# A change to a kernel

A Trainium2 kernel in Tile. Each change is traced through the code before it is run; then its result is given, and at the end why.

## The inputs

From the reference program:

~~~python
D_MODEL = 1024
BATCH = 1
SEQ = 256
DEPTH = 1
GRID_W = 64
D_MIX = D_MODEL
HEAD_DIM = 64
N_Q_HEADS = 8
N_KV_HEADS = 2
GQA_GROUP = N_Q_HEADS // N_KV_HEADS
ATTN_W = N_Q_HEADS * HEAD_DIM
KV_W = N_KV_HEADS * HEAD_DIM
LRU_W = D_MIX - ATTN_W
LRU_BLOCKS = 8
LRU_BW = LRU_W // LRU_BLOCKS
LRU_C = 8.0
CONV_W = 4
CONV_PAD_L = 2
ROPE_THETA = 10000.0
ROPE_HALF = HEAD_DIM // 2
Q_BLOCK = 128
N_EXPERTS = 32
TOP_K = 4
D_FF = D_MODEL
SWIGLU_ALPHA = 1.702
SWIGLU_LIMIT = 7.0
MOE_BLOCK = 256
NORM_EPS = 1e-5
IN_W = ATTN_W + 2 * KV_W + 2 * LRU_W
kernel_name = 'hybrid_attn_rglru_moe_encoder'
_drawn_inputs = setup_inputs
def setup_inputs(seed: int = 0) -> dict:
    key = jax.random.key(seed)
    ks = jax.random.split(key, 32)
    f32 = jnp.float32
    L = DEPTH
    def nrm(k, shape, fan_in):
        return jax.random.normal(k, shape, f32) * (fan_in ** -0.5)
    def gain(k, shape):
        return 1.0 + 0.05 * jax.random.normal(k, shape, f32)
    def bias(k, shape, s=0.01):
        return s * jax.random.normal(k, shape, f32)
    u = jax.random.uniform(ks[10], (L, 2, LRU_W), f32, minval=0.9, maxval=0.999)
    sgm = u ** (1.0 / LRU_C)
    lru_lam = jnp.log(sgm) - jnp.log1p(-sgm)
    return {
        'x': jax.random.normal(ks[0], (BATCH, SEQ, D_MODEL), f32),
        'norm1_g': gain(ks[1], (L, D_MODEL)),
        'w_in': nrm(ks[2], (L, D_MODEL, IN_W), D_MODEL),
        'q_norm_g': gain(ks[3], (L, HEAD_DIM)),
        'k_norm_g': gain(ks[4], (L, HEAD_DIM)),
        'conv_w': nrm(ks[5], (L, CONV_W, LRU_W), CONV_W),
        'conv_b': bias(ks[6], (L, LRU_W)),
        'lru_wa': nrm(ks[7], (L, 2, LRU_BLOCKS, LRU_BW, LRU_BW), LRU_BW),
        'lru_ba': bias(ks[8], (L, 2, LRU_W), 0.1),
        'lru_wi': nrm(ks[9], (L, 2, LRU_BLOCKS, LRU_BW, LRU_BW), LRU_BW),
        'lru_bi': bias(ks[11], (L, 2, LRU_W), 0.1),
        'lru_lam': lru_lam,
        'attn_out_g': gain(ks[12], (L, ATTN_W)),
        'lru_out_g': gain(ks[13], (L, LRU_W)),
        'w_out': nrm(ks[14], (L, D_MIX, D_MODEL), D_MIX),
        'norm2_g': gain(ks[15], (L, D_MODEL)),
        'w_router': nrm(ks[16], (L, D_MODEL, N_EXPERTS), D_MODEL),
        'b_router': bias(ks[17], (L, N_EXPERTS)),
        'w_gate': nrm(ks[18], (L, N_EXPERTS, D_MODEL, D_FF), D_MODEL),
        'b_gate': bias(ks[19], (L, N_EXPERTS, D_FF)),
        'w_up': nrm(ks[20], (L, N_EXPERTS, D_MODEL, D_FF), D_MODEL),
        'b_up': bias(ks[21], (L, N_EXPERTS, D_FF)),
        'w_down': nrm(ks[22], (L, N_EXPERTS, D_FF, D_MODEL), D_FF),
        'b_down': bias(ks[23], (L, N_EXPERTS, D_MODEL)),
        'final_g': gain(ks[24], (D_MODEL,)),
    }
def setup_inputs(seed=0):
    import zlib
    import numpy as np
    out = dict(_drawn_inputs(seed))
    spreads = {}
    factors = {'b_gate': 8.0, 'b_up': 23.963, 'b_down': 8.0}
    for name, (base, spread) in spreads.items():
        noise = np.random.default_rng([zlib.crc32(name.encode()), seed]).standard_normal(out[name].shape)
        drawn = base * np.exp(spread * noise) if base else spread * noise
        out[name] = __import__('jax').numpy.asarray(drawn.astype(out[name].dtype))
    for name, factor in factors.items():
        out[name] = (out[name] * factor).astype(out[name].dtype)
    return out
~~~

## The kernel

This version passes the check below. Parts that the changes do not touch are left out, as marked.

~~~python
import math
from contextlib import ExitStack
import numpy as np
import concourse.bass as bass
import concourse.tile as tile
from concourse import mybir
from concourse.masks import make_identity
F32 = mybir.dt.float32
BF = mybir.dt.bfloat16
I32 = mybir.dt.int32
F32R = mybir.dt.float32r
AF = mybir.ActivationFunctionType
OP = mybir.AluOpType
# ... lines 14 to 16 left out
D = 1024
T = 256
NT = T // 128
KC = D // 128
# ... lines 21 to 24 left out
LC = LW // 128
E = 32
# ... lines 27 to 29 left out
GRID_W = 64
# ... lines 31 to 33 left out
def rope_table():
# ... lines 35 to 37 left out
    pos = np.stack([tok // GRID_W, tok % GRID_W], 1).astype(np.float32)
    ang = (pos[:, :, None] * inv[None, None, :].astype(np.float32)).astype(np.float32)
# ... lines 40 to 45 left out
def packs(a):
# ... lines 47 to 51 left out
    wr = np.asarray(a["w_router"])[0].reshape(KC, 128, E).transpose(1, 0, 2).reshape(128, -1)
    br = np.broadcast_to(np.asarray(a["b_router"]).reshape(1, E), (128, E))
    return {"pack_a": np.ascontiguousarray(cols),
            "pack_b": np.ascontiguousarray(np.concatenate([rope] + heads + lru, 1)),
            "pack_c": np.ascontiguousarray(np.concatenate([wr, br], 1))}
def bc(ap, shape):
    return ap.to_broadcast(shape)
def body(ctx, tc, A, out):
    nc = tc.nc
# ... lines 61 to 66 stand in the diff
    prm = cst.tile([128, NCOL], F32, name="prm")
    nc.sync.dma_start(prm, A["pack_a"])
    x1 = cst.tile([128, NT, D], F32, name="x1")
    x_d = A["x"][0].rearrange("(t p) d -> p t d", p=128)
    for t in range(NT):
        nc.sync.dma_start(x1[:, t, :], x_d[:, t, :])
    w_in_d = A["w_in"][0].rearrange("(k p) n -> p k n", p=128)
    wi = {}
    def load_w_in(i, parts=1):
        wi[i] = slot([128, KC, 256])
        n = KC // parts
        for j in range(parts):
# ... lines 79 to 87 stand in the diff
    make_identity(nc, ident)
    eps = cst.tile([128, 1], F32, name="eps")
# ... lines 90 to 102 stand in the diff
                        base=0, channel_multiplier=-1)
        G.iota(iota, pattern=[[1, 256]], base=1, channel_multiplier=0, allow_small_or_imprecise_dtypes=True)
        G.tensor_tensor(e4, ident[0:96, 0:32], ident[0:96, 32:64], OP.add)
        G.tensor_tensor(emask, e4, ident[0:96, 64:96], OP.add)
        G.tensor_tensor(wr, wr, bc(pcols("norm2_g", KC)[:, :, None], [128, KC, E]), OP.mult)
    pos = cst.tile([128, NT, E], F32, name="pos")
    gates = cst.tile([128, NT, E], F32, name="gates")
    cnti = cst.tile([1, E], I32, name="cnti")
# ... lines 111 to 114 left out
    def rsqrt(pool, ss, n, scale, eps):
        v = pool.tile([128, n], F32, name=f"rs_v{n}")
        y = pool.tile([128, n], F32, name=f"rs_y{n}", bufs=4 if n < 20 else 1)
        q = pool.tile([128, n], F32, name=f"rs_q{n}")
        V.tensor_scalar(v, ss, scale, eps, op0=OP.mult, op1=OP.add)
        yi = y.bitcast(I32)
        V.tensor_scalar(yi, v.bitcast(I32), 1, None, op0=OP.logical_shift_right)
# ... lines 122 to 124 left out
            V.scalar_tensor_tensor(q, q, -0.5, v, op0=OP.mult, op1=OP.mult)
            V.scalar_tensor_tensor(y, q, 1.5, y, op0=OP.add, op1=OP.mult)
        return y
    w_out_d = A["w_out"][0].rearrange("(c k p) n -> c p k n", k=2, p=128)
    srcs = [A[n][0].rearrange("e (c k p) n -> e c p k n", k=2, p=128) for n in ("w_gate", "w_up", "w_down")]
    plan = [("o", 0, c) for c in (0, 1, 2, 3)] + [(m, e, c) for e in range(E) for m in range(3) for c in range(4)]
    loaded = {}
    def prefetch(n):
# ... lines 133 to 139 stand in the diff
            prefetch(1)
        return [loaded.pop((m, e, c)) for c in range(4)]
    gs = cst.tile([128, NT, 1], F32, name="gs")
    psum = {}
    g = locals()
    front(tc, ctx, A, g)
    experts(tc, A, out, g)
def front(tc, outer, A, g):
    nc = tc.nc
    V, S, G, PE = nc.vector, nc.scalar, nc.gpsimd, nc.tensor
    cst, slot, x1, wi = g["cst"], g["slot"], g["x1"], g["wi"]
    ident, ones = g["ident"], g["ones"]
    pcol, pcols, rsqrt = g["pcol"], g["pcols"], g["rsqrt"]
    prefetch, weights = g["prefetch"], g["weights"]
    load_w_in, A = g["load_w_in"], g["A"]
# ... lines 155 to 162 stand in the diff
            return pp.tile(shape, dt, name="ps", tag="ps")
        pw = ps([128, 128])
        for _ in range(14):
            PE.transpose(pw, ident, ident)
        pkb = fr.tile([128, 384 + 4 * LC * 64], F32, name="pkb")
        nc.sync.dma_start(pkb, A["pack_b"])
        rope = pkb[:, 0:256].rearrange("p (t c d) -> p t c d", t=NT, c=2)
        qkg = pkb[:, 256:384].rearrange("p (u d) -> p u d", u=2)
        wg = pkb[:, 384:].rearrange("p (k d c j) -> p k d c j", k=2, d=2, c=LC)
        load_w_in(2)
        load_w_in(0)
        ss1 = fr.tile([128, NT], F32, name="ss1")
        xT = slot([128, KC, T])
        xH = slot([128, KC, T], F32R)
        xL = slot([128, KC, T], F32R)
        S.activation(ss1, ones[:, 0:NT], AF.Square)
        lam = pcols("lru_lam", 8)
        cc = fr.tile([128, 8], F32, name="cc")
        cch = fr.tile([128, 8], F32, name="cch")
        e1 = fr.tile([128, 8], F32, name="e1")
        e2 = fr.tile([128, 8], F32, name="e2")
        e3 = fr.tile([128, 8], F32, name="e3")
        S.activation(e1, lam, AF.Abs)
        S.activation(e1, e1, AF.Exp, scale=-1.0)
        V.tensor_scalar(e2, e1, 2.0, None, op0=OP.add)
# ... lines 188 to 194 left out
        for t in range(NT):
            S.activation(scr[:, t, :], x1[:, t, :], AF.Square, accum_out=ss1[:, t:t + 1])
        xu = fr.tile([128, LC, 260], F32, name="xu", tag="xu")
        xc = fr.tile([128, LC, T], F32, name="xc", tag="xc")
        G.memset(xu[:, :, 0:2], 0.0)
        G.memset(xu[:, :, 258:260], 0.0)
        def x_trans(t):
            r = []
            for kg in range(2):
                p = ps([128, 4, 128])
                for k in range(4):
                    kk = kg * 4 + k
                    PE.transpose(p[:, k, :], x1[:, t, kk * 128:(kk + 1) * 128], ident)
# ... lines 208 to 211 left out
        for i, p in enumerate(px):
            t, kg = i // 2, i % 2
            qd = (slice(None), slice(kg * 4, kg * 4 + 4), slice(t * 128, (t + 1) * 128))
            V.tensor_tensor(xT[qd], p, bc(pcols("norm1_g", 4, kg * 4)[:, :, None], [128, 4, 128]), OP.mult)
            S.activation(xH[qd], xT[qd], AF.Copy)
            G.tensor_tensor(xL[qd], xT[qd], xH[qd].bitcast(F32), OP.subtract)
        rstd1 = rsqrt(fr, ss1, NT, 1.0 / D, 1e-5)
# ... lines 219 to 222 left out
        V.tensor_scalar(e2, lam, 0.0, 4.0, op0=OP.min, op1=OP.mult)
        V.tensor_tensor(cc, e3, e2, OP.add)
        V.tensor_scalar(cch, cc, 0.5, None, op0=OP.mult)
        hb = fr.tile([128, 16], F32, name="hb")
        V.tensor_scalar(hb, pcols("lru_ba", 16), 0.5, None, op0=OP.mult)
        rbc = fr.tile([128, T], F32, name="rbc")
        wh, wl = {}, {}
        def split_high(i, eng=None):
            wh[i] = slot([128, KC, 256], F32R)
            if eng is None:
                S.activation(wh[i], wi[i], AF.Copy)
            else:
                eng.tensor_copy(wh[i], wi[i])
        def split_low(i, eng):
            wl[i] = slot([128, KC, 256], F32R)
            eng.tensor_tensor(wl[i], wi[i], wh[i].bitcast(F32), OP.subtract)
        def proj_channel(i, h):
            p = ps([128, T])
            cs = slice(h * 128, (h + 1) * 128)
            if i not in wh:
                for k in range(KC):
                    PE.matmul(p, lhsT=wi[i][:, k, cs], rhs=xT[:, k, :], start=k == 0, stop=k == KC - 1)
# ... lines 245 to 248 left out
        def proj_high(p, i, h):
            cs = slice(h * 128, (h + 1) * 128)
            for k in range(KC):
                PE.matmul(p, lhsT=wh[i][:, k, cs], rhs=xH[:, k, :], start=k == 0, stop=False)
                PE.matmul(p, lhsT=wh[i][:, k, cs], rhs=xL[:, k, :], start=False, stop=False)
        def proj_low(p, i, h):
            cs = slice(h * 128, (h + 1) * 128)
            for k in range(KC):
                PE.matmul(p, lhsT=wl[i][:, k, cs], rhs=xH[:, k, :], start=False, stop=k == KC - 1)
        def conv_tap(c, p):
            V.tensor_tensor(xu[:, c, 2:2 + T], p, rbc, OP.mult)
            S.activation(xc[:, c, :], xu[:, c, 0:T], AF.Identity, scale=pcol("conv_w", c),
# ... lines 261 to 265 left out
        TH = slot([128, 2, LC, T])
        TI = slot([128, 2, LC, T])
        AA = slot([128, 2, LC, T])
        def gates_z(c, d):
            p = ps([128, 2, T])
            for kd_ in range(2):
                for n in range(2):
                    sl = slice(n * 64, n * 64 + 64)
                    PE.matmul(p[sl, kd_, :], lhsT=wg[sl, kd_, d, c, :], rhs=xc[sl, c, :], start=True, stop=True)
            return p
        def gates_act(c, d, p):
            j = d * LC + c
            S.activation(TH[:, d, c, :], p[:, 0, :], AF.Tanh, scale=0.5, bias=hb[:, j:j + 1])
            S.activation(TI[:, d, c, :], p[:, 1, :], AF.Tanh, scale=0.5, bias=hb[:, 8 + j:9 + j])
            S.activation(AA[:, d, c, :], TH[:, d, c, :], AF.Exp, scale=cc[:, j:j + 1], bias=cc[:, j:j + 1])
            S.activation(TH[:, d, c, :], TH[:, d, c, :], AF.Tanh, scale=cch[:, j:j + 1], bias=cch[:, j:j + 1])
        def gates_ti(c):
            V.scalar_tensor_tensor(TI[:, :, c, :], TI[:, :, c, :], 1.0, bc(xc[:, c:c + 1, :], [128, 2, T]),
                                   op0=OP.add, op1=OP.mult)
        p0 = proj_channel(3, 0)
        pb = ps([128, NT, 128])
        for t in range(NT):
            PE.matmul(pb[:, t, :], lhsT=bc(rstd1[:, t:t + 1], [128, 128]), rhs=ident, start=True, stop=True)
        split_high(4)
        split_low(4, G)
        S.activation(rbc, pb.rearrange("p a b -> p (a b)"), AF.Copy)
# ... lines 292 to 298 stand in the diff
        for c in range(2):
            proj_high(p23[c], 4, c)
        for c in range(2):
            proj_low(p23[c], 4, c)
        conv_tap(0, p0)
        conv_sum(0)
        split_high(2)
        split_low(2, G)
# ... lines 307 to 309 left out
        split_low(0, G)
# ... lines 311 to 318 left out
        tq = fr.tile([128, NT, 2, HD], F32, name="tq")
        G.tensor_scalar(qkg[:, 0, :], qkg[:, 0, :], HD ** -0.5, None, op0=OP.mult)
        for t in range(NT):
            G.tensor_tensor(tq[:, t], rope[:, t], bc(qkg[:, 0:1, :], [128, 2, HD]), OP.mult)
            G.tensor_tensor(rope[:, t], rope[:, t], bc(qkg[:, 1:2, :], [128, 2, HD]), OP.mult)
        tk = rope
        split_low(1, G)
        hq = slot([128, NT, 768])
        rr = scr[:, 0, 0:768].rearrange("p (u n) -> p u n", u=3)
        def proj_token(i):
            p = ps([128, NT, 256])
            for t in range(NT):
                ts = slice(t * 128, (t + 1) * 128)
                for k in range(KC):
                    PE.matmul(p[:, t, :], lhsT=xL[:, k, ts], rhs=wh[i][:, k, :], start=k == 0, stop=False)
                    PE.matmul(p[:, t, :], lhsT=xH[:, k, ts], rhs=wh[i][:, k, :], start=False, stop=False)
                for k in range(KC):
                    PE.matmul(p[:, t, :], lhsT=xH[:, k, ts], rhs=wl[i][:, k, :], start=False, stop=k == KC - 1)
            return p
        def head_ss(lo, n, dst):
            for t in range(NT):
                h = hq[:, t, lo:lo + n * HD]
                V.tensor_tensor(rr[:, 0, 0:n * HD], h, h, OP.mult)
                V.tensor_reduce(dst[:, t], rr[:, 0, 0:n * HD].rearrange("p (h d) -> p h d", d=HD),
# ... lines 343 to 349 left out
        for t in range(NT):
            S.activation(hq[:, t, 512:768], pkv[:, t, :], AF.Copy, scale=rstd1[:, t:t + 1])
        split_high(6)
        split_low(6, G)
# ... lines 354 to 357 left out
        ssk = fr.tile([128, NT, NKV], F32, name="ssk")
        ssq = fr.tile([128, NT, NH], F32, name="ssq")
        kd = fr.tile([128, NT, NKV, 2, HD], F32, name="kd", tag="kd")
        head_ss(512, NKV, ssk)
        rk = rsqrt(fr, ssk.rearrange("p a b -> p (a b)"), NT * NKV, 1.0 / HD, 1e-6)
        for t in range(NT):
            kh = hq[:, t, 512:640].rearrange("p (h d) -> p h d", d=HD)
            V.tensor_tensor(kh, kh, bc(rk[:, t * 2:t * 2 + 2, None], [128, 2, HD]), OP.mult)
            a, b = rr[:, 1, 0:128], rr[:, 2, 0:128]
            for x_, u in ((a, 0), (b, 1)):
                V.tensor_tensor(x_.rearrange("p (h d) -> p h d", d=HD), kh, bc(tk[:, t, u:u + 1, :], [128, 2, HD]),
# ... lines 369 to 380 left out
        def rope_q(i, eng, t0=None):
            lo = i * 256
            w = rp if i == 0 else rr[:, 1:3]
            for t in range(NT) if t0 is None else (t0,):
                src = hq[:, t, lo:lo + 256].rearrange("p (h d) -> p h d", d=HD)
                a, b = w[:, 0], w[:, 1]
                for x_, u in ((a, 0), (b, 1)):
                    eng.tensor_tensor(x_.rearrange("p (h d) -> p h d", d=HD), src,
                                      bc(tq[:, t, u:u + 1, :], [128, 4, HD]), OP.mult)
# ... lines 390 to 392 left out
                eng.tensor_tensor(o4[:, :, 0, :], a4[:, :, 0, :], b4[:, :, 1, :], OP.subtract)
                eng.tensor_tensor(o4[:, :, 1, :], a4[:, :, 1, :], b4[:, :, 0, :], OP.add)
        gg = slot([128, 2, LC, T])
# ... lines 396 to 399 left out
        def gate_gelu(h, eng):
            cs = slice(2 * h, 2 * h + 2)
            S.activation(gt[:, cs], gx[:, cs], AF.Square)
            eng.tensor_scalar(gt[:, cs], gt[:, cs], 0.044715, 1.0, op0=OP.mult, op1=OP.add)
            eng.tensor_tensor(gt[:, cs], gt[:, cs], gx[:, cs], OP.mult)
            S.activation(gt[:, cs], gt[:, cs], AF.Tanh, scale=math.sqrt(2.0 / math.pi))
        qT = fr.tile([128, 4, T], F32, name="qT", tag="xu")
        kT = fr.tile([128, NKV, T], F32, name="kT")
        def k_trans():
            p = ps([128, NKV, NT, 128])
            for v in range(NKV):
                for t in range(NT):
                    PE.transpose(p[:, v, t, :], kd[:, t, v].rearrange("p u d -> p (u d)"), ident)
            S.activation(kT.rearrange("p a b -> p (a b)"), p.rearrange("p v a b -> p (v a b)"), AF.Copy)
        def q_trans(t):
            p = ps([128, 4, 128])
            for j in range(4):
                PE.transpose(p[:, j, :], hq[:, t, j * 128:(j + 1) * 128], ident)
            S.activation(qT[:, :, t * 128:(t + 1) * 128], p, AF.Copy)
        at = pkb[:, 384:896].rearrange("p (c q) -> p c q", c=LC)
        mx = fr.tile([128, NT, 8], F32, name="mx")
        sm = fr.tile([128, NT, 8], F32, name="sm")
        ssa = fr.tile([128, NT], F32, name="ssa")
        mT = slot([128, KC, T])
        pso = {}
        def scores(t, v):
            pv = [ps([128, 2, T]) for _ in range(2)]
            for jj in range(2):
                for u in range(2):
                    sl = slice(u * 64, u * 64 + 64)
                    PE.matmul(pv[u][:, jj, :], lhsT=qT[sl, 2 * v + jj, t * 128:(t + 1) * 128],
                              rhs=kT[sl, v, :], start=True, stop=True)
            return pv
        def score_exp(t, v, pv):
            for u in range(2):
                V.tensor_reduce(mx[:, t, 4 * v + u:4 * v + u + 3:2], pv[u], axis=AX.X, op=OP.max)
            hs = slice(4 * v, 4 * v + 4)
            f = rq[:, t * 8 + 4 * v:t * 8 + 4 * v + 4]
            V.scalar_tensor_tensor(mx[:, t, hs], mx[:, t, hs], -1.0, f, op0=OP.mult, op1=OP.mult)
            pb = slot([128, 2, 4, T])
            for h in range(4):
                hh = 4 * v + h
                S.activation(pb[:, 0, h, :], pv[h % 2][:, h // 2, :], AF.Exp, scale=f[:, h:h + 1],
                             bias=mx[:, t, hh:hh + 1], accum_out=sm[:, t, hh:hh + 1])
            return pb
        def normalize(t, v, pb):
            hs = slice(4 * v, 4 * v + 4)
            V.reciprocal(sm[:, t, hs], sm[:, t, hs])
            if t == 1:
                G.tensor_tensor(pb[:, 0], pb[:, 0], bc(sm[:, t, hs, None], [128, 4, T]), OP.mult)
# ... lines 450 to 452 left out
        def p_trans(pb):
            pr = pb[:, 0]
            pT = pb[:, 1].rearrange("p h (kc q) -> p h kc q", kc=2)
            for hh in range(2):
                p = ps([128, 2, 2, 128])
                for h2 in range(2):
                    for kc in range(2):
                        PE.transpose(p[:, h2, kc, :], pr[:, hh * 2 + h2, kc * 128:(kc + 1) * 128], ident)
                S.activation(pT[:, 2 * hh:2 * hh + 2], p, AF.Copy)
        def attend(t, v, pb):
            if t not in pso:
                pso[t] = ps([128, 4, 128]) if t == 0 else pt_([128, 4, 128], "pu", 1)
# ... lines 465 to 472 left out
        def attend_end(t):
            po = pso[t]
            V.tensor_tensor(mT[:, 0:4, t * 128:(t + 1) * 128], po,
                            bc(pcols("attn_out_g", 4)[:, :, None], [128, 4, 128]), OP.mult)
            S.activation(at, po, AF.Square)
        def attend_sum():
            at1 = fr.tile([128, 128], F32, name="at1")
            V.tensor_reduce(at1, at.rearrange("p c q -> p q c"), axis=AX.X, op=OP.add)
            return at1
        def attend_ss(t, at1):
            p = ps([128, 1]) if t == 0 else pt_([128, 1], "pg", 1)
            PE.matmul(p, lhsT=at1, rhs=ones[:, 0:1], start=True, stop=True)
            V.tensor_copy(ssa[:, t:t + 1], p)
        bl = {}
        def bias_load(h):
            bl[h] = fr.tile([32, FF], F32, name="bl", tag=("xc", "xu")[h])
            nc.gpsimd.dma_start(bl[h], A[("b_gate", "b_up")[h]][0])
        def bias_split(h, i):
            b = bl[h]
            if i == 0:
                S.activation(b3[0:32, h], b, AF.Copy)
                G.tensor_tensor(b, b, b3[0:32, h], OP.subtract)
            elif i == 1:
                b2 = fr.tile([32, FF], BF, name="b2", tag="kd")
                S.activation(b2, b, AF.Copy)
                G.tensor_tensor(b, b, b2, OP.subtract)
                S.activation(b3[32:64, h], b2, AF.Copy)
            else:
                S.activation(b3[64:96, h], b, AF.Copy)
        def lru_mix(d):
# ... lines 503 to 505 left out
            else:
                G.tensor_tensor(TI[:, d], TI[:, d], TH[:, d], OP.mult)
                G.tensor_tensor(TH[:, d], AA[:, d], TI[:, d], OP.mult)
                G.tensor_tensor(TI[:, d], TI[:, d], TH[:, d], OP.add)
        def lru_scan(d):
            for c in range(LC):
                a, b, o = AA[:, d, c, :], TI[:, d, c, :], TH[:, d, c, :]
                if d == 1:
                    a, b, o = a[:, ::-1], b[:, ::-1], o[:, ::-1]
# ... lines 515 to 520 stand in the diff
        rope_q(0, G)
        k_trans()
        gates_ti(2)
        gates_ti(3)
        for d in range(2):
            S.activation(TH[:, d], TH[:, d], AF.Sqrt, scale=-1.0)
        S.activation(e1, e1, AF.Tanh)
        for t in range(NT):
            V.tensor_scalar(hq[:, t, 256:512], pq[1][:, t, :], rstd1[:, t:t + 1], None, op0=OP.mult)
            rope_ss(t)
            rope_q(1, V, t)
        rq = rsqrt(fr, ssq.rearrange("p a b -> p (a b)"), NT * NH, 1.0 / HD, 1e-6)
        pg0 = [proj_channel(5, c) for c in range(2)]
        q_trans(0)
        ps00, ps01 = scores(0, 0), scores(0, 1)
        lru_mix(1)
# ... lines 537 to 543 stand in the diff
        g["late_constants"]()
        normalize(0, 0, pb00)
        lru_mix(0)
        normalize(0, 1, pb01)
        lru_scan(0)
        lru_scan(1)
        G.tensor_tensor(TH[:, 0], TH[:, 0], TH[:, 1], OP.add)
        gate_evac(1, pg1)
        p_trans(pb00)
        p_trans(pb01)
        gate_gelu(1, V)
        ps10 = scores(1, 0)
# ... lines 556 to 561 stand in the diff
        at0 = attend_sum()
        V.scalar_tensor_tensor(gx, gt, 1.0, gx, op0=OP.add, op1=OP.mult)
# ... lines 564 to 575 stand in the diff
            for k in range(4):
                kk = half * 4 + k
                PE.matmul(p, lhsT=mT[:, kk, t * 128:(t + 1) * 128],
                          rhs=wo[kk // 2][:, kk % 2, d * 512:(d + 1) * 512], start=k == 0, stop=k == 3)
            return p
        def out_add(p, rs, t, d):
            xs = x1[:, t, d * 512:(d + 1) * 512]
            V.scalar_tensor_tensor(xs, p, rs, xs, op0=OP.mult, op1=OP.add)
        def rms(ss, n):
            S.activation(ss, ss, AF.Sqrt, scale=1.0 / n, bias=eps)
            V.reciprocal(ss, ss)
        ss2 = fr.tile([128, NT, 2], F32, name="ss2")
        pa0 = [out_proj(ps([128, 512]), 0, 0, d) for d in range(2)]
# ... lines 589 to 593 left out
        pl0 = [out_proj(ps([128, 512]), 1, 0, d) for d in range(2)]
        pl_ = ps([128, NT])
        for t in range(NT):
            PE.matmul(pl_[:, t:t + 1], lhsT=gs1[:, t * 128:(t + 1) * 128], rhs=ones[:, 0:1], start=True, stop=True)
# ... lines 598 to 602 left out
        def x2_sq(t, d):
            S.activation(pkb[:, 896:1408], x1[:, t, d * 512:(d + 1) * 512], AF.Square,
                         accum_out=ss2[:, t, d:d + 1])
        def x2_eps(t):
            V.tensor_scalar(ss2[:, t, 0:1], ss2[:, t, 0:1], 1.0 / D, 1e-5, op0=OP.mult, op1=OP.add)
# ... lines 608 to 613 left out
        pa_ = outer.enter_context(tc.tile_pool(name="pa", bufs=1, space=PSUM))
        pe_ = outer.enter_context(tc.tile_pool(name="pe", bufs=1, space=PSUM))
        def pt_(shape, tag="pt", bufs=2):
            return pe_.tile(shape, F32, name=tag, tag=tag, bufs=bufs)
        acc = [[pa_.tile([128, 512], F32, name=f"acc{t}{d}") for d in range(2)] for t in range(NT)]
        g["psum"].update(ps=pt_, acc=acc)
        def x2_trans(t, kg):
            p = pt_([128, 4, 128])
            for k in range(4):
                kk = kg * 4 + k
                PE.transpose(p[:, k, :], x1[:, t, kk * 128:(kk + 1) * 128], ident)
# ... lines 625 to 627 left out
        def x2_rstd(t):
            S.activation(rstd2[:, t], ss2[:, t, 1:2], AF.Sqrt, scale=1.0 / D, bias=ss2[:, t, 0:1])
            V.reciprocal(rstd2[:, t], rstd2[:, t])
        lg = fr.tile([128, NT, E], F32, name="lg")
        m8 = fr.tile([128, NT, 8], F32, name="m8")
        sel = fr.tile([128, NT, E], F32, name="sel")
        eq = fr.tile([128, NT, E], F32, name="eq")
        pre = fr.tile([128, NT, E], F32, name="pre")
        need = fr.tile([128, NT, 1], F32, name="need")
        def logits(t, kg):
            for k in range(4 * kg, 4 * kg + 4):
                PE.matmul(pl[:, t, :], lhsT=x2T[:, k, t * 128:(t + 1) * 128], rhs=wr[:, k, :],
                          start=k == 0, stop=k == KC - 1)
        def choose(t):
            V.scalar_tensor_tensor(lg[:, t], pl[:, t], rstd2[:, t], br, op0=OP.mult, op1=OP.add)
            V.max(out=m8[:, t], in_=lg[:, t])
            thr = bc(m8[:, t, TOPK - 1:TOPK], [128, E])
            V.tensor_tensor(sel[:, t], lg[:, t], thr, OP.is_gt)
            V.tensor_tensor(eq[:, t], lg[:, t], thr, OP.is_equal)
            V.tensor_reduce(need[:, t], sel[:, t], axis=AX.X, op=OP.add)
            V.tensor_tensor_scan(pre[:, t], ones[:, 0:E], eq[:, t], need[:, t], op0=OP.mult, op1=OP.add)
            V.scalar_tensor_tensor(eq[:, t], pre[:, t], float(TOPK), eq[:, t], op0=OP.is_le, op1=OP.mult)
            V.tensor_tensor(sel[:, t], sel[:, t], eq[:, t], OP.add)
        def open_acc(t, d):
            PE.matmul(acc[t][d], lhsT=ident, rhs=x1[:, t, d * 512:(d + 1) * 512], start=True, stop=False)
        pl1 = out_proj(acc[1][1], 1, 1, 0)
# ... lines 654 to 659 stand in the diff
        bias_split(0, 2)
        bias_split(1, 1)
        pl1 = out_proj(acc[1][0], 1, 1, 1)
        out_add(pl1, ssl[:, 1:2], 1, 1)
        attend_ss(1, at1)
        rms(ssa[:, 1:2], LW)
        x2T = slot([128, KC, T])
        for kg in range(2):
            x2_evac(x2_trans(0, kg), 0, kg)
        pa1 = out_proj(acc[0][1], 0, 1, 0)
# ... lines 670 to 673 left out
        pl = pt_([128, NT, E], "pg", 1)
# ... lines 675 to 677 left out
        pa1 = out_proj(acc[0][0], 0, 1, 1)
        px = x2_trans(1, 0)
        S.activation(x2T[:, 0:4, 128:256], px, AF.Copy)
# ... lines 681 to 688 left out
        pk = pt_([128, NT, E], "pu", 1)
        PE.matmul(pk[:, 0], lhsT=upper, rhs=sel[:, 0], start=True, stop=True)
        PE.matmul(pk[:, 1], lhsT=ones, rhs=sel[:, 0], start=True, stop=False)
# ... lines 692 to 694 left out
        PE.matmul(pk[:, 1], lhsT=upper, rhs=sel[:, 1], start=False, stop=True)
        pc = pt_([1, E])
        for t in range(NT):
            PE.matmul(pc, lhsT=ones[:, 0:1], rhs=sel[:, t], start=t == 0, stop=t == NT - 1)
        open_acc(0, 0)
        V.scalar_tensor_tensor(pos, pk, 1.0, sel, op0=OP.add, op1=OP.mult)
        V.tensor_copy(cnti, pc)
        nm = fr.tile([128, NT, 1], F32, name="nm")
        G.tensor_scalar(nm, m8[:, :, 0:1], -1.0, None, op0=OP.mult)
        for t in range(NT):
            S.activation(gates[:, t], lg[:, t], AF.Exp, bias=nm[:, t, :])
        G.tensor_tensor(gates, gates, sel, OP.mult)
def experts(tc, A, out, g):
# ... lines 708 to 742 stand in the diff
            p = ps([128, 4, 2, 64])
            for c in range(4):
                PE.transpose(p[:, c].rearrange("p a b -> p (a b)"), xr[:, c * 128:(c + 1) * 128], ident)
            V.tensor_tensor(dst.rearrange("p (h c) s -> p c h s", h=2), p, n2, OP.mult)
        def ffn1(w, xT, e, which, tag="pu"):
            p = ps([128, 512], tag, 1)
            for h in range(2):
                PE.matmul(p[h * 64:h * 64 + 64, :], lhsT=bc(emask[:, e:e + 1], [96, 64]),
                          rhs=b3[:, which, h * 512:(h + 1) * 512], start=True, stop=False)
            for k in range(KC):
                for h in range(2):
                    PE.matmul(p[h * 64:h * 64 + 64, :], lhsT=xT[:, k, :],
                              rhs=w[k // 2][:, k % 2, h * 512:(h + 1) * 512], start=False, stop=k == KC - 1)
            return p
        def act_gate(p, gp):
            sg = wk.tile([128, 512], F32, name="sg", tag="sg")
            V.tensor_scalar(gp, p, LIMIT, None, op0=OP.min)
            S.activation(sg, gp, AF.Sigmoid, scale=ALPHA)
            V.tensor_tensor(gp, gp, sg, OP.mult)
        def act_up(p, gp):
            u = wk.tile([128, 512], F32, name="sg", tag="sg")
            V.tensor_scalar(u, p, LIMIT, -LIMIT, op0=OP.min, op1=OP.max)
            V.scalar_tensor_tensor(gp, u, 1.0, gp, op0=OP.add, op1=OP.mult)
        def h_trans(h, hT):
            p = ps([128, 4, 128])
            for c in range(4):
                PE.transpose(p[:, c, :], h[:, c * 128:(c + 1) * 128], ident)
            S.activation(hT, p.rearrange("p a b -> p (a b)"), AF.Copy)
        def ffn2(w, hT, flip):
            p = ps([128, 512], "pu", 1)
            for j in range(KC):
                hf, c = j // 4, j % 4
                for q in range(2):
                    d = q ^ flip
                    PE.matmul(p[q * 64:q * 64 + 64, :], lhsT=hT[:, c * 128 + hf * 64:c * 128 + hf * 64 + 64],
                              rhs=w[j // 2][:, j % 2, d * 512:(d + 1) * 512], start=j == 0, stop=j == KC - 1)
            return p
        def overflow(cnt, fn, b=1):
            with tc.If(cnt > 64 * b, preferred_fallthrough_block=False):
# ... lines 782 to 794 stand in the diff
                    PE.transpose(p[:, t, d, :], gd[:, t, d].rearrange("p a b -> p (a b)"), ident)
            gT = wk.tile([128, NT, 2, 128], F32, name="gT")
            S.activation(gT, p, AF.Copy)
            return gT
        def add_b_down():
            bs = slot([E, D + T])
            bd, gts = bs[:, 0:D], bs[:, D:].rearrange("p (t q) -> p t q", t=NT)
            nc.gpsimd.dma_start(bd, A["b_down"][0])
            p = ps([E, NT, 128])
            for t in range(NT):
                PE.transpose(p[:, t, :], gates[:, t, :], ident)
            V.tensor_copy(gts, p)
            for t in range(NT):
                for d in range(2):
                    PE.matmul(acc[t][d], lhsT=gts[:, t, :], rhs=bd[:, d * 512:(d + 1) * 512], start=False, stop=False)
        st = {}
        gs = g["gs"]
        def gate_norm():
            V.tensor_reduce(gs, gates, axis=AX.X, op=OP.add)
            V.reciprocal(gs, gs)
            V.tensor_tensor(gates, gates, bc(gs, [128, NT, E]), OP.mult)
        def pair_scatter(gT, last):
# ... lines 817 to 863 stand in the diff
            pg = ffn1(wg, xT, e, 0, "pg")
            if not last:
# ... lines 866 to 877 stand in the diff
                gather_trans(xr, xT)
                overflow(cnt, ov_out(e, wd))
            else:
                overflow(cnt, ov_gate(e, wg))
                overflow(cnt, ov_up(e, wu))
            if e % 2 == 0 and e > 0:
# ... lines 884 to 915 stand in the diff
    with ExitStack() as ctx:
        body(ctx, tc, A, out)
def kernel(**inputs):
    import concourse.bacc as _bacc
    from concourse.bass_utils import run_bass_kernel_spmd as _run
    nc = _bacc.Bacc("TRN2", target_bir_lowering=False, num_devices=1)
    arrays, A = {}, {}
    src = {n: inputs[n] for n in _INS}
    src.update(packs(inputs))
    for name, a in src.items():
        a = np.ascontiguousarray(a)
        arrays[f"in_{name}_dram"] = a
        A[name] = nc.dram_tensor(f"in_{name}_dram", a.shape, mybir.dt.from_np(a.dtype), kind="ExternalInput").ap()
    out = nc.dram_tensor("out_0_dram", (1, T, D), F32, kind="ExternalOutput").ap()
    with tile.TileContext(nc) as tc:
        build(tc, A, out)
    r = _run(nc, [arrays], core_ids=[0])
    return r.results[0]["out_0_dram"]
~~~

## The check

Each version is built for the chip and then run in the instruction-level simulator with its race detector on. The run must end, and the outputs must be finite and agree with the reference within bounds. A version can fail by a data race, a semaphore race, a deadlock, NaN or inf, wrong values, a read of memory that it has not written, or a refusal by the build. The simulator fills memory that was never written with NaN and refuses most reads of bytes that still belong to an earlier tile. Tile gives a tile its slot at its first write; tiles of one tag take their slots in the order in which the code first writes them, while other ready work may be reordered; a deadlock over slots is found when the kernel is built.

## Change 1, to the kernel above

~~~diff
--- before.py
+++ after.py
@@ -61,6 +61,8 @@
     V, S, G, PE = nc.vector, nc.scalar, nc.gpsimd, nc.tensor
     ring = ctx.enter_context(tc.tile_pool(name="ring", bufs=RING))
     cst = ctx.enter_context(tc.tile_pool(name="cst", bufs=1))
+    fctx = ExitStack()
+    fr = fctx.enter_context(tc.tile_pool(name="fr", bufs=1))
     ctx.enter_context(tc.manual_schedule())
     def slot(shape, dt=F32):
         return ring.tile(shape, dt, name="w", tag="w")
@@ -79,9 +81,8 @@
             nc.sync.dma_start(wi[i][:, j * n:(j + 1) * n, :], w_in_d[:, j * n:(j + 1) * n, i * 256:(i + 1) * 256])
     load_w_in(3, 2)
     load_w_in(4)
-    wrb = cst.tile([128, KC + 1, E], F32, name="wrb")
+    wrb = fr.tile([128, KC + 1, E], F32, name="wrb")
     wr, br = wrb[:, 0:KC], wrb[:, KC]
-    fgrow = cst.tile([KC, 128], F32, name="fgrow")
     scr = slot([128, NT, D])
     b3 = cst.tile([96, 2, FF], BF, name="b3")
     ident = cst.tile([128, 128], F32, name="ident")
@@ -90,13 +91,13 @@
     V.memset(eps, 1e-5)
     magic = cst.tile([128, 20], I32, name="magic")
     V.memset(magic, 0x5F3759DF)
-    ones = cst.tile([128, 128], F32, name="ones")
+    ones = fr.tile([128, 128], F32, name="ones")
     V.memset(ones, 1.0)
-    upper = cst.tile([128, 128], F32, name="upper")
+    upper = fr.tile([128, 128], F32, name="upper")
     rstd2 = cst.tile([128, NT, 1], F32, name="rstd2")
     iota = cst.tile([128, 4, 64], F32, name="iota")
     emask = cst.tile([96, E], BF, name="emask")
-    e4 = cst.tile([96, E], F32, name="e4")
+    e4 = fr.tile([96, E], F32, name="e4")
     def late_constants():
         G.memset(upper, 1.0)
         G.affine_select(out=upper, in_=upper, pattern=[[1, 128]], compare_op=OP.is_gt, fill=0.0,
@@ -133,7 +134,11 @@
         for _ in range(n):
             m, e, c = plan.pop(0)
             s = slot([128, 2, D])
-            nc.sync.dma_start(s, w_out_d[c] if m == "o" else srcs[m][e, c])
+            if (m, e, c) == (2, E - 1, 3):
+                for k in range(2):
+                    nc.sync.dma_start(s[:, k], srcs[m][e, c][:, k])
+            else:
+                nc.sync.dma_start(s, w_out_d[c] if m == "o" else srcs[m][e, c])
             loaded[m, e, c] = s
     def weights(m, e):
         while (m, e, 3) not in loaded:
@@ -155,8 +160,8 @@
     scr, wr, br, b3 = g["scr"], g["wr"], g["br"], g["b3"]
     pos, gates, cnti, upper = g["pos"], g["gates"], g["cnti"], g["upper"]
     eps, rstd2 = g["eps"], g["rstd2"]
-    with ExitStack() as ctx:
-        fr = ctx.enter_context(tc.tile_pool(name="fr", bufs=1))
+    fr = g["fr"]
+    with g["fctx"] as ctx:
         pctx = ctx.enter_context(ExitStack())
         pp = pctx.enter_context(tc.tile_pool(name="pf", bufs=8, space=PSUM))
         def ps(shape, dt=F32):
@@ -292,7 +297,6 @@
         load_w_in(1)
         load_w_in(5)
         load_w_in(6)
-        nc.sync.dma_start(g["fgrow"], A["final_g"].rearrange("(n p) -> n p", p=128))
         nc.sync.dma_start(g["wrb"].rearrange("p a b -> p (a b)"), A["pack_c"])
         p1 = proj_channel(3, 1)
         p23 = [ps([128, T]) for _ in range(2)]
@@ -515,6 +519,7 @@
                 V.tensor_tensor_scan(o, a, b, 0.0, op0=OP.mult, op1=OP.add)
         prefetch(2)
         pq = [proj_token(0), proj_token(1)]
+        prefetch(3)
         for t in range(NT):
             V.tensor_scalar(hq[:, t, 0:256], pq[0][:, t, :], rstd1[:, t:t + 1], None, op0=OP.mult)
         head_ss(0, 4, ssq[:, :, 0:4])
@@ -537,7 +542,9 @@
         pb00 = score_exp(0, 0, ps00)
         pb01 = score_exp(0, 1, ps01)
         q_trans(1)
+        prefetch(2)
         pg1 = [proj_channel(6, c) for c in range(2)]
+        prefetch(2)
         gate_evac(0, pg0)
         gate_gelu(0, G)
         bias_load(0)
@@ -556,6 +563,7 @@
         attend(0, 0, pb00)
         attend(0, 1, pb01)
         ps11 = scores(1, 1)
+        prefetch(2)
         pb10 = score_exp(1, 0, ps10)
         attend_end(0)
         pb11 = score_exp(1, 1, ps11)
@@ -564,12 +572,14 @@
         V.scalar_tensor_tensor(gx, TH[:, 0], 0.25, gx, op0=OP.mult, op1=OP.mult)
         for c in range(LC):
             S.activation(mT[:, LC + c, :], gx[:, c, :], AF.Copy, scale=pcol("lru_out_g", c))
+        prefetch(3)
         S.activation(gt, gx, AF.Square)
         normalize(1, 0, pb10)
         normalize(1, 1, pb11)
         bias_load(1)
         gs1 = fr.tile([128, T], F32, name="gs1")
         V.tensor_reduce(gs1, gt.rearrange("p c q -> p q c"), axis=AX.X, op=OP.add)
+        prefetch(1)
         wo = weights("o", 0)
         ssl = fr.tile([128, NT], F32, name="ssl")
         def out_proj(p, half, t, d):
@@ -654,6 +664,7 @@
         out_add(pl1, ssl[:, 1:2], 1, 0)
         attend(1, 0, pb10)
         attend(1, 1, pb11)
+        prefetch(2)
         attend_end(1)
         x2_rstd(0)
         at1 = attend_sum()
@@ -708,35 +719,31 @@
     nc = tc.nc
     V, S, G, PE = nc.vector, nc.scalar, nc.gpsimd, nc.tensor
     slot, x1, pos, gates, rstd2 = g["slot"], g["x1"], g["pos"], g["gates"], g["rstd2"]
-    ident, ones, iota, emask, b3, cnti = g["ident"], g["ones"], g["iota"], g["emask"], g["b3"], g["cnti"]
+    ident, iota, emask, b3, cnti = g["ident"], g["iota"], g["emask"], g["b3"], g["cnti"]
     pcols, rsqrt, weights = g["pcols"], g["rsqrt"], g["weights"]
     with ExitStack() as ctx:
         wk = ctx.enter_context(tc.tile_pool(name="wk", bufs=1))
         ps, acc = g["psum"]["ps"], g["psum"]["acc"]
         go = [wk.tile([128, 512], F32, name=f"go{b}") for b in range(3)]
         Y = [wk.tile([128, 512], F32, name=f"Y{d}") for d in range(2)]
-        xo = [wk.tile([128, 512], F32, name=f"xo{b}") for b in range(2)]
+        xo = wk.tile([128, KC, 64], F32, name="xo")
+        gTo = wk.tile([128, NT, 128], F32, name="gTo")
         n2 = bc(pcols("norm2_g", KC).rearrange("p (h c) -> p c h", h=2)[:, :, :, None], [128, 4, 2, 64])
         ssf = wk.tile([128, NT, 2], F32, name="ssf")
-        gTo = xo[0][:, 0:256].rearrange("p (t q) -> p t q", t=NT)
-        xo = [x_.rearrange("p (k s) -> p k s", k=KC) for x_ in xo]
-        slo = wk.tile([128, NT, 64], F32, name="slo")
-        def select(e, b, scaled=True):
-            sl = slo if b else wk.tile([128, NT, 64], F32, name="sl")
-            V.tensor_tensor(sl, bc(iota[:, b:b + 1, :], [128, NT, 64]),
-                            bc(pos[:, :, e:e + 1], [128, NT, 64]), OP.is_equal)
-            if not scaled:
-                return sl
-            sr = slo if b else wk.tile([128, NT, 64], F32, name="sr")
-            V.tensor_tensor(sr, sl, bc(rstd2, [128, NT, 64]), OP.mult)
-            return sl, sr
+        def pick(eng, dst, e, b, weight):
+            for t in range(NT):
+                eng.tensor_scalar(dst[:, t], iota[:, b], pos[:, t, e:e + 1], weight[:, t], op0=OP.is_equal, op1=OP.mult)
+        def select(e, b):
+            sr = wk.tile([128, NT, 64], F32, name="sro" if b else "sr")
+            pick(V, sr, e, b, rstd2)
+            return sr
         def gather(sl):
             p = ps([128, 512])
             for t in range(NT):
                 for h in range(2):
-                    PE.matmul(p[h * 64:h * 64 + 64, :], lhsT=sl[1][:, t, :], rhs=x1[:, t, h * 512:(h + 1) * 512],
+                    PE.matmul(p[h * 64:h * 64 + 64, :], lhsT=sl[:, t, :], rhs=x1[:, t, h * 512:(h + 1) * 512],
                               start=t == 0, stop=t == NT - 1)
-            xr = wk.tile([128, 512], F32, name="xr")
+            xr = wk.tile([128, 512], F32, name="sg", tag="sg")
             S.activation(xr, p, AF.Copy)
             return xr
         def gather_trans(xr, dst):
@@ -782,13 +789,13 @@
                 fn(b)
                 if b < 3:
                     overflow(cnt, fn, b + 1)
-        def combine(e, sl):
-            if e % 2 == 0:
-                st["gd"] = wk.tile([128, NT, 2, 2, 64], F32, name="gd")
-            for d in range(2):
-                G.tensor_tensor(st["gd"][:, :, d, (e % 2) ^ d, :], sl[0], bc(gates[:, :, e:e + 1], [128, NT, 64]), OP.mult)
-        def pair_weights():
-            gd = st["gd"]
+        def combine(e):
+            gd = wk.tile([128, NT, 2, 2, 64], F32, name="gd", tag="gd")
+            for u in range(2):
+                for d in range(2):
+                    pick(G, gd[:, :, d, u ^ d, :], e - 1 + u, 0, gates[:, :, e - 1 + u:e + u])
+            return gd
+        def pair_weights(gd):
             p = ps([128, NT, 2, 128])
             for t in range(NT):
                 for d in range(2):
@@ -817,47 +824,48 @@
             for t in range(NT):
                 for d in range(2):
                     PE.matmul(acc[t][d], lhsT=gT[:, t, d, :], rhs=Y[d], start=False, stop=last)
+        def one_weights(gT, eng, e, b):
+            gdo = wk.tile([128, NT, 2, 64], F32, name="sg", tag="sg")
+            for u in range(2):
+                pick(eng, gdo[:, :, u], e, b, gates[:, :, e:e + 1])
+            p = ps([128, NT, 128])
+            for t in range(NT):
+                PE.transpose(p[:, t, :], gdo[:, t].rearrange("p a b -> p (a b)"), ident)
+            S.activation(gT, p, AF.Copy)
+        def one_scatter(gT, y, last):
+            for t in range(NT):
+                for d in range(2):
+                    hs = slice(d * 64, d * 64 + 64)
+                    PE.matmul(acc[t][d], lhsT=gT[hs, t, :], rhs=y[hs, :], start=False, stop=last)
         def ov_gate(e, wg):
             def fn(b):
-                x_ = xo[min(b, 2) - 1]
-                gather_trans(gather(select(e, b)), x_)
-                act_gate(ffn1(wg, x_, e, 0), go[b - 1])
+                gather_trans(gather(select(e, b)), xo)
+                act_gate(ffn1(wg, xo, e, 0), go[b - 1])
             return fn
         def ov_up(e, wu):
             def fn(b):
-                x_ = xo[min(b, 2) - 1]
-                if b > 1:
-                    gather_trans(gather(select(e, b)), x_)
-                act_up(ffn1(wu, x_, e, 1), go[b - 1])
+                gather_trans(gather(select(e, b)), xo)
+                act_up(ffn1(wu, xo, e, 1), go[b - 1])
                 h_trans(go[b - 1], go[b - 1])
             return fn
         def ov_out(e, wd):
             def fn(b):
-                sl = select(e, b, False)
-                gdo = wk.tile([128, NT, 2, 64], F32, name="sg", tag="sg")
-                for u in range(2):
-                    V.tensor_tensor(gdo[:, :, u, :], sl, bc(gates[:, :, e:e + 1], [128, NT, 64]), OP.mult)
-                p = ps([128, NT, 128])
-                for t in range(NT):
-                    PE.transpose(p[:, t, :], gdo[:, t].rearrange("p a b -> p (a b)"), ident)
-                S.activation(gTo, p, AF.Copy)
+                one_weights(gTo, V, e, b)
                 S.activation(go[b - 1], ffn2(wd, go[b - 1], 0), AF.Copy)
-                for t in range(NT):
-                    for d in range(2):
-                        hs = slice(d * 64, d * 64 + 64)
-                        PE.matmul(acc[t][d], lhsT=gTo[hs, t, :], rhs=go[b - 1][hs, :], start=False, stop=False)
+                one_scatter(gTo, go[b - 1], False)
             return fn
         sl = select(0, 0)
         xT = wk.tile([128, KC, 64], F32, name="xT")
         gather_trans(gather(sl), xT)
         gate_norm()
-        combine(0, sl)
         S.activation(ssf[:, 0, 0:1], gs[:, 0], AF.Sigmoid)
         for e in range(E):
             last = e == E - 1
             wg, wu, wd = weights(0, e), weights(1, e), weights(2, e)
             cnt = nc.values_load(cnti[:, e:e + 1], engines=(ET.PE, ET.DVE, ET.Activation), min_val=0, max_val=T)
             gp = wk.tile([128, 512], F32, name="gp")
+            if e % 2 == 1 and not last:
+                gd = combine(e)
             if not last:
                 sl = select(e + 1, 0)
                 overflow(cnt, ov_gate(e, wg))
@@ -866,12 +874,14 @@
                 overflow(cnt, ov_up(e, wu))
             act_gate(pg, gp)
             act_up(ffn1(wu, xT, e, 1), gp)
-            if e % 2 == 1:
-                gT = pair_weights()
+            if e >= E - 2:
+                g1 = wk.tile([128, NT, 128], F32, name="g1")
+                one_weights(g1, G, e, 0)
+            elif e % 2 == 1:
+                gT = pair_weights(gd)
             if not last:
                 xr = gather(sl)
-                combine(e + 1, sl)
-            hT = wk.tile([128, 512], F32, name="hT")
+            hT = wk.tile([128, 512], F32, name="gd", tag="gd")
             h_trans(gp, hT)
             if not last:
                 xT = wk.tile([128, KC, 64], F32, name="xT")
@@ -884,32 +894,38 @@
                 pair_scatter(gT, False)
             if e == 2:
                 add_b_down()
-            py = ffn2(wd, hT, e % 2)
-            for q in range(2):
-                S.activation(Y[q ^ (e % 2)][q * 64:q * 64 + 64, :], py[q * 64:q * 64 + 64, :], AF.Copy)
+            if e < E - 2:
+                py = ffn2(wd, hT, e % 2)
+                for q in range(2):
+                    S.activation(Y[q ^ (e % 2)][q * 64:q * 64 + 64, :], py[q * 64:q * 64 + 64, :], AF.Copy)
+            else:
+                S.activation(Y[e % 2], ffn2(wd, hT, 0), AF.Copy)
             if e == E - 2:
-                fgb = slot([128, NT, D])[:, 0]
+                one_scatter(g1, Y[0], False)
+                fgs = slot([128, NT, D])
+                fgb, fgrow = fgs[:, 0], fgs[0:KC, 1, 0:128]
+                nc.gpsimd.dma_start(fgrow, A["final_g"].rearrange("(n p) -> n p", p=128))
                 for h in range(2):
                     p = ps([128, 4, 128])
                     for c in range(4):
                         k = h * 4 + c
-                        PE.matmul(p[:, c, :], lhsT=bc(ident[0:KC, k:k + 1], [KC, 128]), rhs=g["fgrow"],
+                        PE.matmul(p[:, c, :], lhsT=bc(ident[0:KC, k:k + 1], [KC, 128]), rhs=fgrow,
                                   start=True, stop=True)
                     V.tensor_copy(fgb[:, h * 512:(h + 1) * 512], p.rearrange("p a b -> p (a b)"))
         S.activation(ssf[:, 0, 0:1], gs[:, 0], AF.Sqrt)
         overflow(cnt, ov_out(E - 1, wd))
-        pair_scatter(gT, True)
+        one_scatter(g1, Y[1], True)
         res, dump = slot([128, NT, D]), slot([128, NT, D])
         o_d = out[0].rearrange("(t p) d -> t p d", p=128)
         for t in range(NT):
             for d in range(2):
                 S.activation(dump[:, t, d * 512:(d + 1) * 512], acc[t][d], AF.Square, accum_out=ssf[:, t, d:d + 1])
+                V.tensor_tensor(res[:, t, d * 512:(d + 1) * 512], acc[t][d], fgb[:, d * 512:(d + 1) * 512], OP.mult)
             V.tensor_tensor(ssf[:, t, 0:1], ssf[:, t, 0:1], ssf[:, t, 1:2], OP.add)
             S.activation(ssf[:, t, 0:1], ssf[:, t, 0:1], AF.Sqrt, scale=1.0 / D, bias=g["eps"])
             V.reciprocal(ssf[:, t, 0:1], ssf[:, t, 0:1])
-            for d in range(2):
-                V.scalar_tensor_tensor(res[:, t, d * 512:(d + 1) * 512], acc[t][d], ssf[:, t, 0:1],
-                                       fgb[:, d * 512:(d + 1) * 512], op0=OP.mult, op1=OP.mult)
+            V.tensor_scalar(res[:, t, 0:512], res[:, t, 0:512], ssf[:, t, 0:1], None, op0=OP.mult)
+            S.activation(res[:, t, 512:D], res[:, t, 512:D], AF.Copy, scale=ssf[:, t, 0:1])
             nc.sync.dma_start(o_d[t], res[:, t, :])
 _INS = ["x", "w_in", "w_out", "w_gate", "b_gate", "w_up", "b_up", "w_down", "b_down", "final_g"]
 def build(tc, A, out):
~~~

### Trace

1. Hunks in order.
   - `fr` opens in `body` on `fctx`.
   - `wrb`, `ones`, `upper` and `e4` move from `cst` to `fr`, and `fgrow` leaves `cst`.
   - The last weight chunk loads in two DMAs.
   - `front` closes `fctx`, and the early `final_g` DMA goes.
   - Seven calls, prefetch(3), (2), (2), (2), (3), (1), (2) besides the kept (2), take ring tag "w" slots earlier.
   - `experts` gets `pick`, a single `xo`, its own `gTo`, and tag "sg" for `xr` and `gdo`.
   - `combine` makes a whole pair in tag "gd", which `hT` shares.
   - Experts 30 and 31 use `g1` and `one_scatter`.
   - `fgrow` lives in the `fgs` ring slot.
   - The final scaling is split between VectorE and ScalarE.

2. Lifetime of the moved tiles. Does anything read `ones`, `upper`, `e4` or `wrb` after `fr` closes? `late_constants` is called inside `front`. `choose` reads `br`, `logits` reads `wr`, and the rank matmuls read `upper` and `ones`, all in `front`. `experts` no longer unpacks `ones`, and its printed functions do not name it. `emask`, `iota`, `rstd2`, `ident` and `b3` remain in `cst`. `wrb` is still written by the sync DMA of `pack_c` before `late_constants` scales it. Those reads all end inside the pool.

3. Space. `cst` loses 1152+512+512+512+128 = 2816 B and `fr` gains 2304 B, so their sum falls by 512 B.
   - Old `wk`: go 6144, Y 4096, xo 4096, slo/sl/sr 1536, ssf 16, and xr, sg, gp, xT, hT, gd, gT 14336, about 30.2 KB.
   - New `wk`: 6144 + 4096 + 2048 (xo) + 1024 (gTo) + 16 + 1024 (sr, sro) + sg, xT, gp, gd, gT 10240 + g1 1024 = 25616 B.
   
   Both phases shrink, with `RING` not in the diff.

4. Ring slots. A prefetch claims a slot in code order. Each wait then points at earlier code, so a cycle needs more live tiles than `RING`, which is left out. Live counts from printed lines:
   - After `pb01`: xH, xL, TH, TI, AA, hq, up to two tiles for block 6, five prefetched, pb00, pb01 = 15.
   - prefetch(2) after `q_trans(1)`: 17, since hq may still hold the values for `attend`.
   - `pg1` then ends xH, xL and block 6: 13, and the next prefetch(2) gives 15.
   - gg is first written in `gate_evac(0, pg0)`, TI and AA end at the scans, and `attend(0, ...)` ends pb00 and pb01: 12. prefetch(2), pb10, pb11 and mT give 17.
   - TH ends at the `gx` product: 16, and prefetch(3) gives 19.
   - gg ends at `gs1`, and prefetch(1) gives 19.
   - After `attend(1, 1)`, hq, pb10 and pb11 end: 16. prefetch(2) gives 18, and `x2T` makes 19.
   
   The peak sits at 19.

5. Is 19 slots credible? About 208 KiB is usable per partition. Old `wk` is 30.2 KB and old `cst` roughly 18 KB, leaving room for about 20 slots of 8192 B. The constant itself is unseen, so this is a residual risk and no found fault.

6. Plan order. Prefetched chunks total 2+3+2+2+2+3+1 = 15 before `weights("o", 0)`, which pops the four "o" chunks and leaves 11. Two more make 13. `weights(0..2, 0)` consumes 12, and the thirteenth is (0,1,0). `weights` tests `(m, e, 3) not in loaded`, so it loads three more for that matrix. The plan cannot run out. For chunk (2,31,3), `s[:, k]` and `srcs[m][e, c][:, k]` are both [128,1024], and k = 0 and 1 cover the slot.

7. `pick`. `dst[:, t]` is [128,64], `iota[:, b]` is [128,64], `pos[:, t, e:e + 1]` is [128,1], and `weight[:, t]` is [128,1] for both `rstd2` and the `gates` slice. The scalars share fp32. Unchosen tokens have pos 0 and iota starts at 1, so the product is 0 for them. It equals the old is_equal followed by a multiply. On GpSimd all operands are SBUF. The Trainium skill does not say whether that engine takes two pointer scalars in this form; nothing printed forbids it.

8. Engines in the conditional. `cnt` is loaded for PE, DVE and Activation. Inside `overflow`, `select` uses V, `one_weights(gTo, V, e, b)` uses V, and the rest is PE, S and V. The G picks (`combine` and `one_weights(g1, G, e, 0)`) lie outside any If.

9. Tag "sg", one buffer. In a trip: `act_gate` writes and reads sg, `act_up` writes and reads u, `gdo` (e≥30) is written and transposed, then `xr` is written. Does anything take the tag before `gather_trans(xr, xT)`? Only `hT`, `h_trans` and the `xT` tile stand between, and none uses it. `ov_out` takes `gdo` afterwards. In `ov_gate` and `ov_up`, `xr` is read by `gather_trans` before the activation temporary is made. Order holds.

10. Tag "gd", one buffer. Trip 1: `combine(1)` writes after `ffn2` of expert 0 read the old `hT`; `pair_weights(gd)` reads it; then `h_trans` writes the new `hT`. Trip 29 is the same, for experts 28 and 29. In trips 30 and 31 no pair exists. Columns `u ^ d` reproduce the old `(e % 2) ^ d`, and weights `gates[:, :, e - 1 + u:e + u]` follow u. `gate_norm` precedes all of them.

11. Shared `xo`. `ov_gate` may leave block 3 in it. `ov_up` now gathers again for every b, block 1 included, so no stale block is used. `go[b - 1]` still carries the gate result.

12. Last experts. At e=30 `pair_scatter(gT, False)` consumes Y[0] and Y[1] of 28 and 29 before `Y[0]` is rewritten. `ffn2(wd, hT, 0)` puts output half d on rows 64d. `g1` repeats the weights on both row halves, and `one_scatter` multiplies `gT[hs]` by `y[hs]` into `acc[t][d]`. At e=31 `g1` is rewritten after the e=30 scatter has read it, and `Y[1]` is whole. The final scatter has `stop=True` once per bank, after `ov_out(31)`. No new `start=True` touches these banks, so sums survive. Can two row tiles meet in one bank? d=0 rows go to acc[t][0] and d=1 rows to acc[t][1], always different banks.

13. `fgs`. The GpSimd DMA fills `fgs[0:8, 1, 0:128]`. The matmul takes K=8 at partition 0, with `ident[0:KC, k:k + 1]` broadcast. V copies fill `fgs[:, 0]`, which is disjoint. Trip 31 adds 12 weight slots, then `res` and `dump`: at most 15 live.

14. Ending. `res` is acc times `fgb`, then times the reciprocal RMS, halves on V and S, both before the store. Each V read has one PSUM input. S and V reads of one acc bank are ordered by the bank tracking. The algebra is unchanged.

15. Weighing. No certain fault appears. The riskiest new accesses are the earlier ring claims, bounded by the 19 count at `x2T = slot([128, KC, T])`, and the shared "gd" buffer, closed by `pair_weights(gd)` standing before `h_trans(gp, hT)`. The forecast is a pass, with a slot deadlock as the leading alternative.

Verdict before the run: it passes the check (chance of passing: 82 in 100).

### Result

The version passed the check.

## Why change 1 passed

A near version deadlocked:

~~~text
DeadlockException: Deadlock detected!
Tile gd_1568 (needed by I-1567, BassTileConditionalBlock from kernel.py::788) is waiting for a slot of tag 'gd' (without tag= or offset=, a tile's tag is its name) of pool 'wk' (bufs=1); all of that tag's slots are held by gd_1553.
Tile w_2180 (needed by I-2181, InstDMACopy from kernel.py::141) is waiting for a slot of tag 'w' (without tag= or offset=, a tile's tag is its name) of pool 'ring' (bufs=20); all of that tag's slots are held by w_1080, w_1082, w_1682, w_1684, w_1686, w_1688, w_1690, w_1692, w_1694, w_1696, w_1698, w_1700, w_1702, w_2172, w_2174, w_2176, w_2178, w_954, w_956, w_967.
[cut]
~~~

From that version to this one:

~~~diff
--- before.py
+++ after.py
@@ -826,5 +826,5 @@
                     PE.matmul(acc[t][d], lhsT=gT[:, t, d, :], rhs=Y[d], start=False, stop=last)
         def one_weights(gT, eng, e, b):
-            gdo = wk.tile([128, NT, 2, 64], F32, name="gd", tag="gd")
+            gdo = wk.tile([128, NT, 2, 64], F32, name="sg", tag="sg")
             for u in range(2):
                 pick(eng, gdo[:, :, u], e, b, gates[:, :, e:e + 1])
~~~

The easiest place to break is the one-buffer tag "gd", now shared by the pair weights and `hT = wk.tile([128, 512], F32, name="gd", tag="gd")`. `h_trans(gp, hT)` fills `hT`, `overflow(cnt, ov_out(e, wd))` follows, and only later does `ffn2(wd, hT, ...)` read it. Any tile that `ov_out` takes must therefore not need `hT`'s slot.

The protecting line is `gdo = wk.tile([128, NT, 2, 64], F32, name="sg", tag="sg")`. The previous "sg" tile at that point is `xr`, whose last reader, `gather_trans(xr, xT)`, is written before the conditional.

The near version put `gdo` in "gd". The message says that gd_1568, needed by a `BassTileConditionalBlock`, waits while gd_1553 holds the only slot. Likely these are `gdo` in `ov_out` and `hT`; the message does not name them so. The block waits for `hT` to be released, and its release needs `ffn2`, written after the block on the same engines. The full ring (bufs=20, w_2180 waiting) is likely a consequence.

The rule, from the message and the code: first writes within a tag follow code order, and a tile first written before an older tile's last reader cannot share its only slot if that reader is held behind the write, as here, where the conditional block is scheduled as a unit and `ffn2` is written after it on the same engines. The other uses of "gd" are ordered: `pair_weights(gd)` precedes `h_trans`, and `combine` follows the previous trip's `ffn2`.

The trace in hindsight. The forecast was right, but the deciding step is incomplete. Step 10 covers `combine`, `pair_weights` and `h_trans`, yet never asks what the conditional between `h_trans` and `ffn2` takes from "gd". Step 9 places `gdo` in "sg" after `xr`, which supplies the protecting fact, without linking it to the live `hT`. Step 15 therefore names only half of the closure.

An entry of step 4 is false, and step 15 repeats it: `x2T` does not make 19. `out_proj(acc[1][0], 1, 1, 1)`, written before `x2T = slot([128, KC, T])`, is the last reader of `wo[2]` and `wo[3]`, so by step 4's own count 18 falls to 16 and `x2T` makes 17. The peak of 19 stands at the earlier points, so the forecast is not affected. The other sums recount: 2816, 2304, 30224 and 25616 bytes, 15 prefetched chunks, 15 live at the end.

Step 4's count of 19 rests partly on left-out lines, and step 5's 18 KB and 20 slots on a guess; the message confirms bufs=20. The pass settles the doubts on build space, slot deadlock and the builder's acceptance of the two-scalar GpSimd form in step 7; behaviour on a chip is not run.

To carry over. When tiles are moved to a shared one-buffer tag, list every tile of that tag first written between another's write and its last read, including those inside a conditional block placed between them.
